# A change to a kernel

A Trainium2 kernel in Tile. Each change is traced through the code before it is run; then its result is given, and at the end why.

## The inputs

From the reference program:

~~~python
D_MODEL = 1024
BATCH = 1
SEQ = 512
DEPTH = 2
CTX_LEN = 256
GRID_W = 64
HEAD_DIM = 64
GROUP_HEADS = 4
GROUP_W = GROUP_HEADS * HEAD_DIM
N_MIXERS = 4
MIX_W = N_MIXERS * GROUP_W
MLA_Q_RANK = 256
MLA_KV_RANK = 128
MLA_NOPE = 64
MLA_ROPE = 32
MLA_V = 64
MLA_BLOCK = 128
RET_CHUNK = 128
NA_KR = 8
NA_KC = 16
SWA_KV_HEADS = 2
SWA_WINDOW = 128
SWA_BLOCK = 128
FFN_HIDDEN = ((8 * D_MODEL + 3 * 256 - 1) // (3 * 256)) * 256
ROPE_THETA = 10000.0
EPS = 1e-6
NEG_INF = -1e30
IN_SIZES = (MLA_Q_RANK, MLA_KV_RANK, MLA_ROPE,
            GROUP_W, GROUP_W, GROUP_W, GROUP_W, GROUP_W,
            GROUP_W, GROUP_W, GROUP_W,
            GROUP_W, SWA_KV_HEADS * HEAD_DIM, SWA_KV_HEADS * HEAD_DIM)
IN_W = sum(IN_SIZES)
IN_SPLIT = tuple(sum(IN_SIZES[:i + 1]) for i in range(len(IN_SIZES) - 1))
kernel_name = 'hybrid_parallel_head_flow_block'
_drawn_inputs = setup_inputs
def setup_inputs(seed: int = 0) -> dict:
    key = jax.random.key(seed)
    ks = jax.random.split(key, 24)
    f32 = jnp.float32
    nrm = lambda k, shape, s: jax.random.normal(k, shape, f32) * s
    H = GROUP_HEADS
    L = DEPTH
    base_decay = jnp.log(2.0 ** (5.0 + jnp.arange(H, dtype=f32)) - 1.0)
    return {
        'x': nrm(ks[0], (BATCH, SEQ, D_MODEL), 1.0),
        'c': nrm(ks[1], (BATCH, D_MODEL), 1.0),
        'ctx': nrm(ks[2], (BATCH, CTX_LEN, D_MODEL), 1.0),
        'c_ctx': nrm(ks[3], (D_MODEL,), 1.0),
        'ada_w': nrm(ks[4], (L, D_MODEL, 6 * D_MODEL), 0.5 * D_MODEL ** -0.5),
        'ada_b': nrm(ks[5], (L, 6 * D_MODEL), 0.02),
        'norm1_g': 1.0 + nrm(ks[6], (L, D_MODEL), 0.02),
        'w_in': nrm(ks[7], (L, D_MODEL, IN_W), D_MODEL ** -0.5),
        'mla_q_norm': 1.0 + nrm(ks[8], (L, MLA_Q_RANK), 0.02),
        'mla_w_uq': nrm(ks[9], (L, MLA_Q_RANK, H * (MLA_NOPE + MLA_ROPE)), MLA_Q_RANK ** -0.5),
        'mla_kv_norm': 1.0 + nrm(ks[10], (L, MLA_KV_RANK), 0.02),
        'mla_w_ukv': nrm(ks[11], (L, MLA_KV_RANK, H * (MLA_NOPE + MLA_V)), MLA_KV_RANK ** -0.5),
        'ret_decay': base_decay[None, None, :] + nrm(ks[12], (L, 2, H), 0.1),
        'na_rpb': nrm(ks[13], (L, H, 2 * NA_KR - 1, 2 * NA_KC - 1), 0.1),
        'swa_sink': nrm(ks[14], (L, H), 0.5),
        'w_out': nrm(ks[15], (L, MIX_W, D_MODEL), MIX_W ** -0.5),
        'norm2_g': 1.0 + nrm(ks[16], (L, D_MODEL), 0.02),
        'ffn_w1': nrm(ks[17], (L, D_MODEL, FFN_HIDDEN), D_MODEL ** -0.5),
        'ffn_w3': nrm(ks[18], (L, D_MODEL, FFN_HIDDEN), D_MODEL ** -0.5),
        'ffn_w2': nrm(ks[19], (L, FFN_HIDDEN, D_MODEL), FFN_HIDDEN ** -0.5),
        'final_norm_g': 1.0 + nrm(ks[20], (D_MODEL,), 0.02),
    }
def setup_inputs(seed=0):
    import zlib
    import numpy as np
    out = dict(_drawn_inputs(seed))
    spreads = {}
    factors = {'norm1_g': 6.781,
     'mla_q_norm': 8.0,
     'mla_w_uq': 2.804,
     'mla_kv_norm': 8.0,
     'na_rpb': 8.0,
     'swa_sink': 8.0,
     'norm2_g': 6.776,
     'final_norm_g': 2.95}
    for name, (base, spread) in spreads.items():
        noise = np.random.default_rng([zlib.crc32(name.encode()), seed]).standard_normal(out[name].shape)
        drawn = base * np.exp(spread * noise) if base else spread * noise
        out[name] = jnp.asarray(drawn.astype(out[name].dtype))
    for name, factor in factors.items():
        out[name] = (out[name] * factor).astype(out[name].dtype)
    return out
~~~

## The kernel

This version passes the check below. Parts that the changes do not touch are left out, as marked.

~~~python
import numpy as np
import concourse.bass as bass
import concourse.tile as tile
from concourse import mybir
F32 = mybir.dt.float32
F32R = mybir.dt.float32r
BF16 = mybir.dt.bfloat16
I32 = mybir.dt.int32
AF = mybir.ActivationFunctionType
ALU = mybir.AluOpType
AX = mybir.AxisListType
PSUM = bass.MemoryType.PSUM
DRAM = bass.MemoryType.DRAM
P = 128
D = 1024
NX, NY = 512, 256
NT = NX + NY
LAYERS = 2
HID = 2816
IN_W = 2976
EPS = 1e-6
RS1 = -8192.0
BIG = 1e30
H = 4
DR = 96
VT = ("sh1", "sc1", "g1", "sh2", "sc2", "g2")
# ... lines 27 to 30 left out
    def rope(hd):
        half = hd // 2
        n = half // 2
        inv = (f(10000.0) ** (-np.arange(0, half, 2, dtype=f) / f(half))).astype(f)
        out = np.zeros((2, NX, 2, 2, n), f)
        for i, pos in enumerate((row, col)):
            ang = (pos[:, None] * inv[None, :]).astype(f)
            c, s = np.cos(ang).astype(f), np.sin(ang).astype(f)
            out[0, :, i, 0], out[0, :, i, 1] = c, c
            out[1, :, i, 0], out[1, :, i, 1] = -s, s
        return out.reshape(2, 4, P, hd).transpose(2, 1, 0, 3).copy()
# ... lines 42 to 56 left out
    flip = -(i[:, None] == (i // 16 * 16 + 15 - i % 16)[None, :]).astype(f)
# ... lines 58 to 61 left out
CONST_SHAPES = {k: v.shape for k, v in shape_constants().items()}
def build(tc, I, out, opts=None):
    nc = tc.nc
    pe, act, dve, pool, sp = nc.tensor, nc.scalar, nc.vector, nc.gpsimd, nc.sync
    ctxs = []
    def open_pool(name, bufs=1, **kw):
        cm = tc.tile_pool(name=name, bufs=bufs, **kw)
        p = cm.__enter__()
        ctxs.append(cm)
        return p
    cp = open_pool("const")
    sb = open_pool("sb")
    pp = open_pool("ps", space=PSUM)
    dp = open_pool("dram", space=DRAM)
    BUFS = {"raw": 2, "wh": 4, "wl": 4, "b8": 6, "b3": 14, "xn": 2, "P": 2, "PT": 2, "ldq": 2, "ldr": 2,
# ... lines 77 to 79 left out
    def T(tag, shape, dt=F32, bufs=None):
        uid[0] += 1
        return sb.tile(list(shape), dt, tag=tag, name=f"{tag}_{uid[0]}", bufs=bufs or BUFS[tag])
    def S(tag, n, bufs=3):
        uid[0] += 1
        return sb.tile([P, n], F32, tag=tag, name=f"{tag}_{uid[0]}", bufs=bufs)
    PSB = {"g": 2, "u": 1, "s": 3, "t": 1, "o": 1}
    PSB.update((opts or {}).get("psb", {}))
    M1, M2, M3 = (opts or {}).get("m", ("u", "o", "u"))
    PRI = {}
    PRI.update((opts or {}).get("pri", {}))
    def pri(name):
        return tc.high_priority(PRI.get(name, 0))
    def PS(tag):
        uid[0] += 1
        return pp.tile([P, 512], F32, tag=tag, name=f"p{tag}_{uid[0]}", bufs=PSB[tag])
    def C(name, shape, dt=F32):
        return cp.tile(list(shape), dt, name=name)
    def DT(name, shape):
        return dp.tile(list(shape), F32, name=name)
    rr = {"lo": 0}
    def sub_lo(out, full, hi):
        rr["lo"] += 1
        eng = pool if rr["lo"] % 3 == 0 else dve
        eng.tensor_tensor(out, full, hi.bitcast(F32), op=ALU.subtract)
    ident = C("ident", [P, P])
    sT = C("sT", [P, 8, 32])
# ... lines 107 to 116 left out
    VROW = {}
    def vec_tile(i, srcs):
        a = T("nat", [P, P])
        r = 0
        for name, src in srcs:
            n = src.shape[0] // P
            VROW[name] = (i, r)
            sp.dma_start(a[r:r + n, :], src.rearrange("(k p) -> k p", p=P))
            r += n
        ps = PS("u")
        pe.transpose(ps[:, 0:r], a[0:r, :], ident[0:r, 0:r])
        dve.tensor_copy(vecs[i], ps[:, 0:r])
    def vec(name, k0=0, n=1):
        i, r = VROW[name]
        return vecs[i][:, r + k0:r + k0 + n]
# ... lines 132 to 148 left out
        sp.dma_start(sink, bass.AP(tensor=s.tensor, offset=s.offset, ap=[[0, P], [H, LAYERS], [1, H]]))
        pool.tensor_scalar(sinkn, sink, -1.0, 1.0, op0=ALU.mult, op1=ALU.mult)
    def rsqrt(a, n, nm):
        y = S("rs_y" + nm, n)
        u = S("rs_t" + nm, n)
        dve.tensor_scalar(y.bitcast(I32), a.bitcast(I32), 1, None, op0=ALU.logical_shift_right)
        dve.tensor_scalar(y.bitcast(I32), y.bitcast(I32), -1, 0x5F3759DF, op0=ALU.mult, op1=ALU.add)
        for _ in range(3):
            dve.tensor_tensor(u, y, y, op=ALU.mult)
            dve.scalar_tensor_tensor(u, u, -0.5, a, op0=ALU.mult, op1=ALU.mult)
            dve.scalar_tensor_tensor(y, u, 1.5, y, op0=ALU.add, op1=ALU.mult)
        return y
    def rsqrt1(a, nm):
        y = S("rs_y" + nm, 1)
        u = S("rs_t" + nm, 1)
        dve.tensor_scalar(y.bitcast(I32), a.bitcast(I32), 1, None, op0=ALU.logical_shift_right)
        dve.tensor_scalar(y.bitcast(I32), y.bitcast(I32), -1, 0x5F3759DF, op0=ALU.mult, op1=ALU.add)
        for c in (-3.0, -12.0, -768.0):
            dve.scalar_tensor_tensor(u, y, a, y, op0=ALU.mult, op1=ALU.mult)
            dve.scalar_tensor_tensor(y, u, c, y, op0=ALU.add, op1=ALU.mult)
        return y
    mod_d = [DT(f"mod_d{l}", [2, 6 * D]) for l in range(LAYERS)]
    modT = [C(f"modT{l}", [P, 2, 4, 8]) for l in range(LAYERS)]
    SLOT = {"sh1": 0, "sc1": 1, "sh2": 2, "sc2": 3}
    def mod_finish(l, v, s, k0, n):
        m = modT[l][:, s, SLOT[v], k0:k0 + n]
        b = vec("b%d" % l, VT.index(v) * 8 + k0, n)
        dve.tensor_tensor(m, m, b, op=ALU.add)
        if v[1] == "c":
            dve.scalar_tensor_tensor(m, m, 1.0, vec("g%s_%d" % (v[2], l), k0, n), op0=ALU.add, op1=ALU.mult)
    def ada_first(hf):
        if hf == 0:
            vec_tile(0, [("b0", I["ada_b"][0]), ("g1_0", I["norm1_g"][0]), ("g2_0", I["norm2_g"][0])])
        ps = PS("o")
        for k in range(8):
            for vi in range(2):
                w = T("qT" if (2 * k + vi) % 7 < 3 else "gate", [P, 512])
                c0 = vi * D + 512 * hf
                sp.dma_start(w, I["ada_w"][0, k * P:(k + 1) * P, c0:c0 + 512])
                g = 2 * vi + k % 2
                with tc.high_priority():
                    pe.matmul(ps[32 * g:32 * g + 32, :], sT[:, k, :], w, start=(k < 2), stop=(k > 5),
                              tile_position=(0, 32 * g))
        rt = T("nat", [P, 512])
        act.activation(rt, ps, AF.Copy)
        pt = PS("o").rearrange("p (a b) -> p a b", a=4)
        for b in range(4):
            pe.transpose(pt[:, b, :], rt[:, b * P:(b + 1) * P], ident)
        half_ = S("adah", 16, bufs=2).rearrange("p (a b c) -> p a b c", a=2, b=2)
        for vi in range(2):
            for s in range(2):
                dve.tensor_copy(half_[:, vi, s, :], pt[:, :, 32 * (2 * vi + 1) + s])
                dve.tensor_tensor(modT[0][:, s, vi, 4 * hf:4 * hf + 4], pt[:, :, 32 * (2 * vi) + s], half_[:, vi, s, :], op=ALU.add)
                mod_finish(0, ("sh1", "sc1")[vi], s, 4 * hf, 4)
    def ada_rest(l, vs, tag="u"):
        todo = [(v, k) for v in vs for k in range(8)]
        W = {}
        def load(i):
            if i < len(todo):
                v, k = todo[i]
                c0 = VT.index(v) * D
                W[i] = T("xn", [P, D])
                sp.dma_start(W[i], I["ada_w"][l, k * P:(k + 1) * P, c0:c0 + D])
        load(0)
        yield
        for i, (v, k) in enumerate(todo):
            load(i + 1)
            if k == 0:
                ps = PS(tag)[:, 0:256]
            w = W.pop(i)
            for g in range(4):
                pe.matmul(ps[32 * g:32 * g + 32, :], sT[:, k, :], w[:, 256 * g:256 * g + 256],
                          start=(k == 0), stop=(k == 7), tile_position=(0, 32 * g))
            if k == 7:
                ada_out(l, v, ps, tag)
            yield
    def ada_out(l, v, ps, tag):
        c0 = VT.index(v) * D
        rt = T("nat", [P, 256])
        if v[0] == "g":
            bt = T("nat", [P, 256])
            pool.memset(bt, 0.0)
            src = I["ada_b"][l, c0:c0 + D]
            for g in range(4):
                sp.dma_start(bt[32 * g:32 * g + 2, :],
                             bass.AP(tensor=src.tensor, offset=src.offset + 256 * g, ap=[[0, 2], [1, 256]]))
            dve.tensor_tensor(rt, ps, bt, op=ALU.add)
            for g in range(4):
                sp.dma_start(mod_d[l][:, c0 + 256 * g:c0 + 256 * g + 256], rt[32 * g:32 * g + 2, :])
        else:
            act.activation(rt, ps, AF.Copy)
            pt = PS(tag)[:, 0:256].rearrange("p (a b) -> p a b", a=2)
            for b in range(2):
                pe.transpose(pt[:, b, :], rt[:, b * P:(b + 1) * P], ident)
            for s in range(2):
                dve.tensor_copy(modT[l][:, s, SLOT[v]].rearrange("p (g b) -> p b g", b=2), pt[:, :, s::32])
                mod_finish(l, v, s, 0, 8)
    def gate_load(l, v):
        vi = VT.index(v)
        res = []
        for s in range(2 if l == 0 else 1):
            for b in range(2):
                t = T("gate", [P, 512])
                src = mod_d[l][s, vi * D + b * 512:vi * D + b * 512 + 512]
                sp.dma_start(t, src.partition_broadcast(P))
                res.append(t)
        return res
    def split_unit(raw_ap, shape):
        hi = T("wh", [P] + shape, F32R)
        lo = T("wl", [P] + shape, F32R)
        act.activation(hi, raw_ap, AF.Copy)
        sub_lo(lo, raw_ap, hi)
        return hi, lo
    def load_nat(w, c0, n, ks=range(8)):
        res = []
        v = w.rearrange("(k p) n -> p k n", p=P)
        for kh in range(ks[0], ks[-1] + 1, 4):
            raw = T("raw", [P, 4, n])
            sp.dma_start(raw, v[:, kh:kh + 4, c0:c0 + n])
            for u in range(0, 4, 2):
                hi, lo = split_unit(raw[:, u:u + 2, :], [2, n])
                for i in range(2):
                    res.append((hi[:, i, :], lo[:, i, :]))
        return res
    def mm3(ps, a, b, first, last):
        pe.matmul(ps, a[0], b[0], start=first, stop=False)
        pe.matmul(ps, a[0], b[1], start=False, stop=False)
        pe.matmul(ps, a[1], b[0], start=False, stop=last)
    def norm_stats(t, inplace=False):
        pcs = pieces(t)
        xn = T("P", [P, 768]) if inplace else T("xn", [P, D])
# ... lines 280 to 292 left out
    def norm_T(l, which, p, blks, hT, ks, tags=("s",)):
# ... lines 294 to 298 left out
        for i2, k2 in enumerate(ks):
            ps = PS(tags[i2 % len(tags)]).rearrange("p (a b) -> p a b", a=2)
            for k in range(2):
                for i in range(2):
                    pe.transpose(ps[:, k, i * P:(i + 1) * P], blks[i][k2 + k], ident)
            hf = T("nat", [P, 2, 256])
            for k in range(2):
                dve.tensor_scalar(hf[:, k], ps[:, k], modT[l][:, s, sc, k2 + k:k2 + k + 1],
                                  modT[l][:, s, sh, k2 + k:k2 + k + 1], op0=ALU.mult, op1=ALU.add)
            act.activation(hi[:, k2:k2 + 2, :], hf, AF.Copy)
            sub_lo(lo[:, k2:k2 + 2, :], hf, hi[:, k2:k2 + 2, :])
    def norm_pair(l, which, p, hT):
        norm_T(l, which, p, [norm_stats(2 * p), norm_stats(2 * p + 1)], hT, range(0, 8, 2))
    def hs(hT, t, k):
        hi, lo = hT[t // 2]
        o = (t % 2) * P
        return hi[:, k, o:o + P], lo[:, k, o:o + P]
    def nat_block(w, c0, n, hT, order, rng=None, filler=None, nf=0):
        W = load_nat(w, c0, n)
        for t in order:
            a, b = rng(t) if rng else (0, n)
            if a is None:
                continue
            ps = PS("g")
            for k in range(8):
                mm3(ps[:, a:b], hs(hT, t, k), (W[k][0][:, a:b], W[k][1][:, a:b]), k == 0, k == 7)
            for _ in range(nf):
                next(filler, None)
            yield t, ps
    def first_block(w, c0, n, hT, order, halves):
        PSs = [PS(x) for x in ("u", "g", "g", "s", "s", "s")]
        for hf in range(2):
            W = halves(hf) or load_nat(w, c0, n, range(4 * hf, 4 * hf + 4))
            for i, t in enumerate(order):
                for k in range(4):
                    mm3(PSs[i], hs(hT, t, 4 * hf + k), W[k], hf == 0 and k == 0, hf == 1 and k == 3)
        for i, t in enumerate(order):
            yield t, PSs[i]
    def swap(ap, g, n):
        return ap.rearrange("p (g h x d) -> p g h x d", g=g, h=2, x=2)[:, :, :, ::-1, :]
    def rope_mul(tab, t, i, g, hd):
        return tab[:, t:t + 1, i, :].to_broadcast([P, g, hd])
    def rope_swap(o5, i5, tab, t, g, hd):
        sn = tab[:, t:t + 1, 1, :].rearrange("p g (h x d) -> p g h x d", h=2, x=2)
        for x in range(2):
            dve.tensor_tensor(o5[:, :, :, x, :], i5[:, :, :, 1 - x, :],
                              sn[:, :, :, x, :].to_broadcast([P, g, 2, hd // 4]), op=ALU.mult)
    def rope(out, ps, g, hd, t, tab, kdup=None):
        tmp = T("rt", [P, g * hd])
        v3 = lambda x: x.rearrange("p (g d) -> p g d", g=g)
        v5 = lambda x: x.rearrange("p (g h x d) -> p g h x d", g=g, h=2, x=2)
        t1 = out[:, 0:g * hd]
        dve.tensor_tensor(v3(t1), v3(ps), rope_mul(tab, t, 0, g, hd), op=ALU.mult)
# ... lines 352 to 358 left out
    def attend_pv(Pm, nblk, vaps, dst):
        PT = T("PT", [P, nblk, P])
# ... lines 361 to 372 left out
    def attend_end(pv, sums):
        if len(sums.shape) == 3:
            t = S("sm", 4)
            dve.tensor_reduce(t, sums, axis=AX.X, op=ALU.add)
            sums = t
        rc = S("rc", 4)
        dve.reciprocal(rc, sums)
        o = T("o", [P, 256])
        dve.tensor_tensor(o.rearrange("p (h d) -> p h d", h=H), pv[:, 0:256].rearrange("p (h d) -> p h d", h=H),
                          rc.unsqueeze(2).to_broadcast([P, H, 64]), op=ALU.mult)
        return o
    def scores(ps, q, k):
        n = len(q)
        for i in range(n):
            pe.matmul(ps, q[i], k[i], start=(i == 0), stop=(i == n - 1))
    def soft_y(q_of, k_of, v_of, negsink=None, sk=None):
        pv = PS("o")
        sums = S("s2", 8).rearrange("p (h a) -> p h a", h=H)
        m = S("m4", 4)
        for hp in range(2):
            A = PS("s")
            for e in range(2):
                h = 2 * hp + e
                scores(A[:, 256 * e:256 * e + 256], q_of(h), k_of(h))
            mh = m[:, 2 * hp:2 * hp + 2]
            dve.tensor_reduce(mh, A.rearrange("p (h k) -> p h k", h=2), axis=AX.X, op=ALU.min)
            if negsink is not None:
                dve.tensor_tensor(mh, mh, negsink[:, 2 * hp:2 * hp + 2], op=ALU.min)
            for e in range(2):
                h = 2 * hp + e
                Pm = T("P", [P, 256])
                act.activation(Pm, A[:, 256 * e:256 * e + 256], AF.Exp, bias=m[:, h:h + 1], scale=-1.0,
                               accum_out=sums[:, h, 0:1])
                attend_pv(Pm, 2, v_of(h), pv[:, h * 64:(h + 1) * 64])
        if negsink is None:
            return attend_end(pv, sums[:, :, 0])
        es = S("es", 4)
        dve.tensor_tensor(es, m, sk, op=ALU.add)
        act.activation(sums[:, :, 1], es, AF.Exp)
        return attend_end(pv, sums)
    def dup(ap, n):
        return ap.rearrange("p (n d) -> p n d", n=n).unsqueeze(2).to_broadcast([P, n, 2, 64])
    def q_stack(src, scale):
        q = T("ldq", [P, H, 2, 64])
        for i in range(2):
            sp.dma_start(q[:, :, i, :], src.rearrange("t (h d) -> t h d", h=H))
        pt = PS("t")
        for h in range(H):
            pe.transpose(pt[:, h * P:(h + 1) * P], q[:, h].rearrange("p a d -> p (a d)"), ident)
        qa = T("qT", [P, H, P], F32R)
        qb = T("qT", [P, H, P], F32R)
        pv = pt.rearrange("p (a b) -> p a b", a=H)
        act.activation(qa, pv, AF.Copy, scale=scale)
        dve.scalar_tensor_tensor(qb, pv, scale, qa.bitcast(F32), op0=ALU.mult, op1=ALU.subtract)
        return lambda h: [qa[:, h, :], qb[:, h, :]]
    def k_stack(dst, kd, n, t, tag="u"):
        pt = PS(tag)
        for i in range(n):
            pe.transpose(pt[:, i * P:(i + 1) * P], kd[:, i].rearrange("p a d -> p (a d)"), ident)
        for i in range(n):
            d = dst[i][:, t * P:(t + 1) * P]
            act.activation(d, pt[:, i * P:(i + 1) * P], AF.Copy)
            dve.tensor_tensor(d[64:128], pt[64:128, i * P:(i + 1) * P], d[64:128].bitcast(F32), op=ALU.subtract)
# ... lines 436 to 438 left out
    def new_xres():
        X = [T("b3", [P, 768]) for _ in range(6)]
        Y = [T("b3", [P, 3, 256]) for _ in range(2)]
        return X, Y
    def pieces(t):
        X, Y = xres
        return [(X[t][:, :], 0, 768), (Y[t // 3][:, t % 3, :], 768, 1024)]
    def half(t, b):
        X, Y = xres
        if b == 0:
            return [(X[t][:, 0:512], 0, 512)]
        return [(X[t][:, 512:768], 0, 256), (Y[t // 3][:, t % 3, :], 256, 512)]
    def src_rows(t, xd):
        if t < 4:
            return xd[t * P:(t + 1) * P, :]
        return y_in[(t - 4) * P:(t - 3) * P, :]
    def load_xres(xd, tiles):
        for t in tiles:
            for ap, a, b in pieces(t):
                sp.dma_start(ap, src_rows(t, xd)[:, a:b])
# ... lines 459 to 490 left out
        for hf in range(2):
# ... lines 492 to 512 left out
    for l in range(LAYERS):
        last = l == LAYERS - 1
        ytiles = (4, 5)
        order = (4, 5, 0, 1, 2, 3) if l == 0 else (0, 1, 2, 3, 4, 5)
        w_in = I["w_in"][l]
        hT = hn
        if l > 0:
            for t in range(4):
                for ap, a, b in pieces(t):
                    sp.dma_start(x_d[t * P:(t + 1) * P, a:b], ap)
        o_d = DT(f"o_d{l}", [NT, D])
        q_d = DT(f"q_d{l}", [NT, 640])
        qn_d = DT(f"qn_d{l}", [NT, 256])
        r_d = DT(f"r_d{l}", [NT, 1280])
        v_d = DT(f"v_d{l}", [NX, 256])
        b_d = DT(f"b_d{l}", [1, 64 + 4 * 465 + 64])
        ntile = 4 if last else 6
        mT = {}
        def rows(t):
            return slice(t * P, (t + 1) * P)
        def hh(h):
            return slice(64 * (h % 2), 64 * (h % 2) + 64)
        def na_proj():
            zt = S("zt", 64, bufs=1)
            pool.memset(zt[0:1], 0.0)
            sp.dma_start(b_d[0:1, 0:64], zt[0:1])
            sp.dma_start(b_d[0:1, 64 + 1860:64 + 1860 + 64], zt[0:1])
            sp.dma_start(b_d[0, 64:64 + 1860].rearrange("(a h b) -> a h b", a=15, h=4), I["na_rpb"][l].rearrange("h a b -> a h b"))
            tb = [T("b3", [P, 8, 2, 48]) for _ in range(2)]
            def na_table():
                flip = T("nat", [P, P])
                sp.dma_start(flip, I["k_flip"])
                raw = T("raw", [P, 8, 4, 48])
                for r in range(8):
                    ap = bass.AP(tensor=b_d.tensor, offset=b_d.offset + 64 + (7 - r) * 124 - 16, ap=[[1, 16], [31, 32], [1, 48]])
                    sp.dma_start(raw[16 * r:16 * r + 16].rearrange("p k h j -> p (k h) j"), ap)
                for i in range(2):
                    for kh in range(0, 8, 4):
                        ps = PS("t")[:, 0:384].rearrange("p (k h j) -> p k h j", k=4, h=2)
                        pe.matmul(ps, flip, raw[:, kh:kh + 4, 2 * i:2 * i + 2, :], start=True, stop=True)
                        act.activation(tb[i][:, kh:kh + 4], ps, AF.Copy)
            kTn = [T("b3", [P, NT], F32R) for _ in range(H)]
            Vyn = T("b3", [P, 2, 256])
            if l == 0:
                blk = first_block(w_in, 1952, 512, hT, order, halves)
            else:
                blk = nat_block(w_in, 1952, 512, hT, order)
            for t, ps in blk:
                if l == 0 and t == order[0]:
                    late_consts()
                    decay_logs()
                kn = T("nat", [P, 512])
                act.activation(kn.rearrange("p (n a d) -> p n a d", n=H, a=2), dup(ps[:, 0:256], H), AF.Copy)
                k_stack(kTn, kn.rearrange("p (n a d) -> p n a d", n=H, a=2), H, t)
                vn = T("o", [P, 256])
                dve.tensor_copy(vn, ps[:, 256:512])
                if t < 4:
                    sp.dma_start(v_d[rows(t), :], vn)
                else:
                    pool.tensor_copy(Vyn[:, t - 4], vn)
            Vw = [T("b3", [P, 3, 256]) for _ in range(3)]
            W0 = (0, 8, 24, 32)
            for cb in range(4):
                for b in range(2):
                    i = cb * 2 + b
                    ap = v_d.rearrange("(r c) d -> r c d", c=64)[4 * b:4 * b + 4, W0[cb]:W0[cb] + 32, :]
                    sp.dma_start(Vw[i // 3][:, i % 3, :], ap)
            filler = ada_rest(0, ("g1", "sh2")) if l == 0 else iter(())
            for t, ps in nat_block(w_in, 1440, 512, hT, order, (lambda t: (0, 512) if (t < 4 or not last) else (None, None)),
                                   filler, 3):
                th = T("nat", [P, 512])
                act.activation(th[:, 0:256], ps[:, 0:256], AF.Tanh, scale=0.5)
                dve.scalar_tensor_tensor(th[:, 0:256], th[:, 0:256], 1.0, ps[:, 0:256], op0=ALU.add, op1=ALU.mult)
                act.activation(th[:, 256:512], ps[:, 256:512], AF.Copy)
                sp.dma_start(r_d[rows(t), 1024:1280], th[:, 0:256])
                if t < 4:
                    for r in range(2):
                        dst = bass.AP(tensor=qn_d.tensor, offset=qn_d.offset + (2 * t + r) * 4096, ap=[[32768, 4], [256, 16], [1, 256]])
                        sp.dma_start(dst, th[64 * r:64 * r + 64, 256:512])
                else:
                    sp.dma_start(qn_d[rows(t), :], th[:, 256:512])
            for _ in filler:
                pass
            na_table()
            def na_attn():
                for t in () if last else ytiles:
                    o = soft_y(q_stack(qn_d[rows(t), :], -0.125), lambda h: [kTn[h][:, NX:NT]] * 2,
                               lambda h: [Vyn[:, i, h * 64:(h + 1) * 64] for i in range(2)])
                    sp.dma_start(o_d[rows(t), 512:768], o)
                for cb in range(4):
                    et = (0, 1, 1, 2)[cb]
                    mo = (16, 8, 8, 0)[cb]
                    w0 = W0[cb]
                    qs_ = q_stack(qn_d[rows(cb), :], -0.125)
                    pv = PS("o")
                    sums = S("s4", 4)
                    for h in range(H):
                        A = PS("s")
                        kk = kTn[h][:, 0:NX].rearrange("p (r c) -> p r c", c=64)[:, :, w0:w0 + 32]
                        loc = A[:, 0:256]
                        q2 = qs_(h)
                        pe.matmul(loc, q2[0], kk, start=True, stop=False)
                        pe.matmul(loc, q2[1], kk, start=False, stop=False)
                        pe.matmul(loc, naone, namask[:, et:et + 1, :].to_broadcast([16, 8, 32]), start=False, stop=True)
                        scores(A[:, 256:512], q2, [kTn[h][:, NX:NT]] * 2)
                        m = S("m1", 1)
                        m2 = S("m1b", 1)
                        dve.tensor_reduce(m2, A[:, 256:512], axis=AX.X, op=ALU.min)
                        l3 = loc.rearrange("p (a b) -> p a b", a=8)
                        dve.tensor_tensor_reduce(l3, l3, tb[h // 2][:, :, h % 2, mo:mo + 32], 1.0, m2[:, 0:1],
                                                 ALU.add, ALU.min, m[:, 0:1])
                        Pm = T("P", [P, 512])
                        act.activation(Pm, A, AF.Exp, bias=m[:, 0:1], scale=-1.0, accum_out=sums[:, h:h + 1])
                        dsl = slice(h * 64, (h + 1) * 64)
                        vs = [Vw[(2 * cb + b) // 3][:, (2 * cb + b) % 3, dsl] for b in range(2)]
                        vs += [Vyn[:, b, dsl] for b in range(2)]
                        attend_pv(Pm, 4, vs, pv[:, dsl])
                    o = attend_end(pv, sums)
                    og = o_d[0:NX, 512:768].rearrange("(r c) d -> r c d", c=64)[:, 16 * cb:16 * cb + 16, :]
                    sp.dma_start(og, o)
            return na_attn
        def mla_proj():
# ... lines 635 to 709 left out
            def mla_attn(t):
# ... lines 711 to 729 left out
                for h in range(H):
                    m2 = S("m2", 2)
                    A = []
# ... lines 733 to 745 left out
        def swa_proj():
# ... lines 747 to 762 left out
            def swa_attn():
                for t in (0, 1, 2, 3) + (() if last else ytiles):
# ... lines 765 to 769 left out
                    else:
# ... lines 771 to 777 left out
                        for h in range(H):
                            A = PS("s")[:, 0:nl * P]
                            B = PS("s")[:, 0:256]
# ... lines 781 to 806 left out
        def ret_proj():
# ... lines 808 to 814 left out
            qdc = T("b3", [P, 2, 2, P])
            qd0 = T("nat", [P, 2, P])
            sp.dma_start(qd0, I["k_qdec"])
            for pr in range(2):
# ... lines 819 to 822 left out
            sp.dma_start(kd0, I["k_kdec"])
            for d in range(2):
                act.activation(kd[:, 4 * d:4 * d + 4], lg[:, l, 4 * d:4 * d + 4], AF.Exp, scale=kd0[:, d:d + 1])
            dve.tensor_scalar(kd, kd, 0.125, None, op0=ALU.mult)
            gC = S("gC", 4, bufs=1)
            act.activation(gC, lg[:, l, 8:12], AF.Exp, scale=float(P))
            filler = ada_rest(0, ("sc2", "g2")) if l == 0 else iter(())
            for t, ps in nat_block(w_in, 416, 512, hT, order, (lambda t: (0, 512) if (t < 4 or not last) else (256, 512)),
                                   filler, 3):
                nt = T("nat", [P, 512])
                a0 = 0 if (t < 4 or not last) else 256
                if t < 4:
                    rope(nt, ps, 8, 64, t, rope64)
                else:
                    act.activation(nt[:, a0:512], ps[:, a0:512], AF.Copy)
                sp.dma_start(r_d[rows(t), a0:512], nt[:, a0:512])
            Us = [T("b3", [P, 3, 256]) for _ in range(2)]
            for t, ps in nat_block(w_in, 928, 512, hT, order, (lambda t: (0, 512) if (t < 4 or not last) else (0, 256))):
                nt = T("nat", [P, 512])
                act.activation(nt[:, 0:256], ps[:, 0:256], AF.Copy)
                if t < 4 or not last:
                    act.activation(nt[:, 256:512], ps[:, 256:512], AF.Tanh, scale=0.5)
                    dve.scalar_tensor_tensor(nt[:, 256:512], nt[:, 256:512], 1.0, ps[:, 256:512], op0=ALU.add, op1=ALU.mult)
                    sp.dma_start(r_d[rows(t), 512:1024], nt)
                kn = T("o", [P, 256])
                sp.dma_start(kn, r_d[rows(t), 256:512])
                vd = T("rt", [P, 2, H, 64])
                for d in range(2):
                    pool.tensor_tensor(vd[:, d], nt[:, 0:256].rearrange("p (h e) -> p h e", h=H),
                                       kd[:, 4 * d:4 * d + 4].unsqueeze(2).to_broadcast([P, H, 64]), op=ALU.mult)
                pu = PS("u")
                for h in range(H):
                    pe.matmul(pu[hh(h), (h // 2) * P:(h // 2 + 1) * P], kn[:, h * 64:(h + 1) * 64], vd[:, :, h, :],
                              start=True, stop=True)
                act.activation(Us[t // 3][:, t % 3, :], pu[:, 0:256], AF.Copy)
            ST = [T("b3", [P, 3, 2, 2, 64]) for _ in range(2)]
# ... lines 859 to 870 left out
            def ret_chunk(t):
                qk = T("ldr", [P, 768])
                sp.dma_start(qk, r_d[rows(t), 0:768])
                gt = T("ldg", [P, 512])
                sp.dma_start(gt, r_d[rows(t), 768:1280])
                pt = PS("t")
                for i in range(4):
                    pe.transpose(pt[:, i * P:(i + 1) * P], qk[:, i * P:(i + 1) * P], ident)
                qkT = T("qT", [P, 4, P])
                act.activation(qkT, pt.rearrange("p (a b) -> p a b", a=4), AF.Copy)
                qd = T("rt", [P, 2, 2, P])
                for d in range(2):
                    pool.tensor_tensor(qd[:, :, d, :], qkT[:, 0:2, :], qdc[:, :, d, :], op=ALU.mult)
                at = [T("P", [P, H, P]) for _ in range(2)]
                for e in range(2):
                    ps = PS("s")
                    for i in range(2):
                        pe.matmul(ps[:, i * P:(i + 1) * P], qkT[64 * e:64 * e + 64, 2 + i, :], qkT[64 * e:64 * e + 64, i, :],
                                  start=True, stop=True)
                    for d in range(2):
                        dve.tensor_tensor(at[d][:, e::2, :], ps[:, 0:256].rearrange("p (h b) -> p h b", h=2),
                                          Dm[d][:, e::2, :], op=ALU.mult)
                po = [PS("s"), PS("s")]
                first = {4: 0, 5: 1}.get(t)
                for d in range(2):
                    for h in range(H):
                        pc = d * 128 + (h // 2) * 64
                        dst = po[h % 2][:, pc:pc + 64]
                        cross = first != d
                        pe.matmul(dst, at[d][:, h, :], qk[:, 512 + h * 64:512 + h * 64 + 64], start=True, stop=not cross)
                        if cross:
                            pe.matmul(dst, qd[hh(h), h // 2, d, :], ST[t // 3][hh(h), t % 3, h // 2, d, :], start=False, stop=True)
                sq = T("rt", [P, 2, 256])
                for e in range(2):
                    act.activation(sq[:, e], po[e][:, 0:256], AF.Square, scale=0.25)
                ms = S("ms8", 8, bufs=2)
                dve.tensor_reduce(ms, sq.rearrange("p e (g f) -> p (e g) f", g=4), axis=AX.X, op=ALU.add)
                dve.tensor_scalar(ms, ms, 4 * EPS, None, op0=ALU.add)
                r = rsqrt(ms, 8, "r")
                gv = gt.rearrange("p (g e f) -> p e g f", g=4, e=2)
                pool.tensor_tensor(gv, gv, r.rearrange("p (e g) -> p e g", e=2).unsqueeze(3).to_broadcast([P, 2, 4, 64]), op=ALU.mult)
                for e in range(2):
                    dve.tensor_tensor(gv[:, e], po[e][:, 0:256].rearrange("p (g f) -> p g f", g=4), gv[:, e], op=ALU.mult)
                o = T("o", [P, 256])
                pool.tensor_tensor(o, gt[:, 0:256], gt[:, 256:512], op=ALU.add)
                sp.dma_start(o_d[rows(t), 256:512], o)
            return ret_chunk
        def merge(t, o):
            p = t // 2
            if t % 2 == 0:
                mT[p] = (T("b8", [P, 8, 256], F32R), T("b8", [P, 8, 256], F32R))
            og = T("xn", [P, 768])
            sp.dma_start(og, o_d[rows(t), 256:1024])
            for half_ in (1, 0):
                ps = PS("t")
                for i in range(4):
                    k = half_ * 4 + i
                    src = o[:, k * P:(k + 1) * P] if k < 2 else og[:, (k - 2) * P:(k - 1) * P]
                    pe.transpose(ps[:, i * P:(i + 1) * P], src, ident)
                tsl = slice((t % 2) * P, (t % 2) * P + P)
                v = ps.rearrange("p (a b) -> p a b", a=4)
                hi = mT[p][0][:, 4 * half_:4 * half_ + 4, tsl]
                act.activation(hi, v, AF.Copy)
                dve.tensor_tensor(mT[p][1][:, 4 * half_:4 * half_ + 4, tsl], v, hi.bitcast(F32), op=ALU.subtract)
        if l == 0:
            blks = {}
            W0_ = []
            def halves(hf):
                ada_first(hf)
                if hf == 0:
                    W0_.append(load_nat(w_in, 1952, 512, range(4)))
                for p in (2, 0, 1):
                    if hf == 0:
                        if p != 2:
                            load_xres(x_in, (2 * p, 2 * p + 1))
                        blks[p] = [norm_stats(t, inplace=True) for t in (2 * p, 2 * p + 1)]
                    norm_T(0, 1, p, blks[p], hT, range(4 * hf, 4 * hf + 4, 2), ("t",))
                return W0_[0] if hf == 0 else None
        na_attn = na_proj()
        na_attn()
        swa_attn = swa_proj()
        swa_attn()
        ret_chunk = ret_proj()
        for t in range(ntile):
            ret_chunk(t)
        mla_attn = mla_proj()
        xd = x_in if l == 0 else x_d
        xres = new_xres()
        load_xres(xd, range(ntile))
        gates = gate_load(l, "g1")
        def gated_add(t, b, ps, gates, eng=pool):
            tm = T("nat", [P, 512])
            dve.tensor_tensor(tm, ps, gates[(0 if t < 4 else 2) + b], op=ALU.mult)
            for ap, a, c in half(t, b):
                eng.tensor_tensor(ap, ap, tm[:, a:c], op=ALU.add)
        merge(0, mla_attn(0))
        h2 = {}
        for b in range(2):
            W = load_nat(I["w_out"][l], b * 512, 512)
            for t in range(ntile):
                if b == 0 and t + 1 < ntile:
                    o = mla_attn(t + 1)
                ps = PS("g")
                for k in range(8):
                    mm3(ps, hs(mT, t, k), W[k], k == 0, k == 7)
                gated_add(t, b, ps, gates, dve if b else pool)
                if b == 0 and t + 1 < ntile:
                    merge(t + 1, o)
                if b == 1 and t % 2:
                    norm_pair(l, 2, t // 2, h2)
        gates = gate_load(l, "g2")
        ntok = ntile * P
        v1 = I["ffn_w1"][l].rearrange("(k p) n -> p k n", p=P)
        v3 = I["ffn_w3"][l].rearrange("(k p) n -> p k n", p=P)
        ada_todo = ada_rest(1, VT, "u") if l == 0 else iter(())
        hn = {}
        def ffn_done(t):
            if last:
                final_norm(t)
            elif t % 2:
                norm_pair(l + 1, 1, t // 2, hn)
        def steps(n):
            for _ in range(n):
                next(ada_todo, None)
        for g in range(11):
            c0 = g * 256
            def tr_units(v):
                raw = T("raw", [P, 8, 256])
                sp.dma_start(raw, v[:, :, c0:c0 + 256])
                us = [split_unit(raw[:, 4 * u:4 * u + 4, :], [4, 256]) for u in range(2)]
                return lambda k, j: (us[k // 4][0][:, k % 4, j * P:(j + 1) * P], us[k // 4][1][:, k % 4, j * P:(j + 1) * P])
            s1 = [T("P", [P, ntok]) for _ in range(2)]
# ... lines 1003 to 1006 left out
            def ffn_up(W, p):
                for j in range(2):
                    ps = PS("s")
                    for k in range(8):
                        mm3(ps[:, 0:256], W(k, j), (h2[p][0][:, k], h2[p][1][:, k]), k == 0, k == 7)
                    sl = slice(p * 256, (p + 1) * 256)
                    if W is W1:
                        act.activation(s1[j][:, sl], ps[:, 0:256], AF.Silu)
                        continue
                    dve.tensor_tensor(s1[j][:, sl], ps[:, 0:256], s1[j][:, sl], op=ALU.mult)
                    act.activation(gh[j][:, sl], s1[j][:, sl], AF.Copy)
                    sub_lo(gl[j][:, sl], s1[j][:, sl], gh[j][:, sl])
            np_ = ntile // 2
            early = np_ - 1 if g == 0 else np_
            for W in (W1, W3):
                for p in range(early):
                    ffn_up(W, p)
                steps(2)
            for p in range(early, np_):
                ffn_up(W1, p)
                ffn_up(W3, p)
            raw = T("raw", [P, 2, D])
            sp.dma_start(raw, I["ffn_w2"][l, c0:c0 + 256, :].rearrange("(k p) n -> p k n", p=P))
            w2 = [split_unit(raw[:, j], [D]) for j in range(2)]
            for t in range(ntile):
                for b in range(2):
                    ps = PS("g")
                    for j in range(2):
                        mm3(ps, (gh[j][:, rows(t)], gl[j][:, rows(t)]),
                            (w2[j][0][:, b * 512:(b + 1) * 512], w2[j][1][:, b * 512:(b + 1) * 512]), j == 0, j == 1)
                    gated_add(t, b, ps, gates, dve if g == 10 else pool)
                if t == 3:
                    steps(1)
                if g == 10:
                    ffn_done(t)
        for _ in ada_todo:
            pass
    for cm in reversed(ctxs):
        cm.__exit__(None, None, None)
_INS = ['x', 'c', 'ctx', 'c_ctx', 'ada_w', 'ada_b', 'norm1_g', 'w_in', 'mla_q_norm', 'mla_w_uq', 'mla_kv_norm',
        'mla_w_ukv', 'ret_decay', 'na_rpb', 'swa_sink', 'w_out', 'norm2_g', 'ffn_w1', 'ffn_w3', 'ffn_w2',
        'final_norm_g']
def kernel(**inputs):
# ... lines 1050 to 1056 left out
    for name, a in named.items():
        arrays[f"in_{name}_dram"] = a
        args[name] = nc.dram_tensor(f"in_{name}_dram", a.shape, mybir.dt.from_np(a.dtype), kind="ExternalInput").ap()
    out = nc.dram_tensor("out_0_dram", (NX, D), F32, kind="ExternalOutput").ap()
# ... lines 1061 to 1065 left out
~~~

## The check

Each version is built for the chip and then run in the instruction-level simulator with its race detector on. The run must end, and the outputs must be finite and agree with the reference within bounds. A version can fail by a data race, a semaphore race, a deadlock, NaN or inf, wrong values, a read of memory that it has not written, or a refusal by the build. The simulator fills memory that was never written with NaN and refuses most reads of bytes that still belong to an earlier tile. Tile gives a tile its slot at its first write; tiles of one tag take their slots in the order in which the code first writes them, while other ready work may be reordered; a deadlock over slots is found when the kernel is built.

## Change 1, to the kernel above

~~~diff
--- before.py
+++ after.py
@@ -322,8 +322,8 @@
             ps = PS("g")
             for k in range(8):
                 mm3(ps[:, a:b], hs(hT, t, k), (W[k][0][:, a:b], W[k][1][:, a:b]), k == 0, k == 7)
-            for _ in range(nf):
-                next(filler, None)
+                if nf and k % (8 // nf) == 8 // nf - 1:
+                    next(filler, None)
             yield t, ps
     def first_block(w, c0, n, hT, order, halves):
         PSs = [PS(x) for x in ("u", "g", "g", "s", "s", "s")]
@@ -539,18 +539,23 @@
             sp.dma_start(b_d[0:1, 64 + 1860:64 + 1860 + 64], zt[0:1])
             sp.dma_start(b_d[0, 64:64 + 1860].rearrange("(a h b) -> a h b", a=15, h=4), I["na_rpb"][l].rearrange("h a b -> a h b"))
             tb = [T("b3", [P, 8, 2, 48]) for _ in range(2)]
+            traw = []
+            def na_table_load():
+                for kh in range(2):
+                    raw = T("PT", [P, 4, 4, 48])
+                    traw.append(raw)
+                    for r in range(8):
+                        ap = bass.AP(tensor=b_d.tensor, offset=b_d.offset + 64 + (7 - r + 4 * kh) * 124 - 16,
+                                     ap=[[1, 16], [31, 16], [1, 48]])
+                        sp.dma_start(raw[16 * r:16 * r + 16].rearrange("p k h j -> p (k h) j"), ap)
             def na_table():
                 flip = T("nat", [P, P])
                 sp.dma_start(flip, I["k_flip"])
-                raw = T("raw", [P, 8, 4, 48])
-                for r in range(8):
-                    ap = bass.AP(tensor=b_d.tensor, offset=b_d.offset + 64 + (7 - r) * 124 - 16, ap=[[1, 16], [31, 32], [1, 48]])
-                    sp.dma_start(raw[16 * r:16 * r + 16].rearrange("p k h j -> p (k h) j"), ap)
                 for i in range(2):
-                    for kh in range(0, 8, 4):
+                    for kh in range(2):
                         ps = PS("t")[:, 0:384].rearrange("p (k h j) -> p k h j", k=4, h=2)
-                        pe.matmul(ps, flip, raw[:, kh:kh + 4, 2 * i:2 * i + 2, :], start=True, stop=True)
-                        act.activation(tb[i][:, kh:kh + 4], ps, AF.Copy)
+                        pe.matmul(ps, flip, traw[kh][:, :, 2 * i:2 * i + 2, :], start=True, stop=True)
+                        act.activation(tb[i][:, 4 * kh:4 * kh + 4], ps, AF.Copy)
             kTn = [T("b3", [P, NT], F32R) for _ in range(H)]
             Vyn = T("b3", [P, 2, 256])
             if l == 0:
@@ -570,6 +575,7 @@
                     sp.dma_start(v_d[rows(t), :], vn)
                 else:
                     pool.tensor_copy(Vyn[:, t - 4], vn)
+            na_table_load()
             Vw = [T("b3", [P, 3, 256]) for _ in range(3)]
             W0 = (0, 8, 24, 32)
             for cb in range(4):
@@ -577,9 +583,9 @@
                     i = cb * 2 + b
                     ap = v_d.rearrange("(r c) d -> r c d", c=64)[4 * b:4 * b + 4, W0[cb]:W0[cb] + 32, :]
                     sp.dma_start(Vw[i // 3][:, i % 3, :], ap)
-            filler = ada_rest(0, ("g1", "sh2")) if l == 0 else iter(())
+            filler = ada0
             for t, ps in nat_block(w_in, 1440, 512, hT, order, (lambda t: (0, 512) if (t < 4 or not last) else (None, None)),
-                                   filler, 3):
+                                   filler, 2):
                 th = T("nat", [P, 512])
                 act.activation(th[:, 0:256], ps[:, 0:256], AF.Tanh, scale=0.5)
                 dve.scalar_tensor_tensor(th[:, 0:256], th[:, 0:256], 1.0, ps[:, 0:256], op0=ALU.add, op1=ALU.mult)
@@ -591,9 +597,8 @@
                         sp.dma_start(dst, th[64 * r:64 * r + 64, 256:512])
                 else:
                     sp.dma_start(qn_d[rows(t), :], th[:, 256:512])
-            for _ in filler:
-                pass
-            na_table()
+                if t == order[-3]:
+                    na_table()
             def na_attn():
                 for t in () if last else ytiles:
                     o = soft_y(q_stack(qn_d[rows(t), :], -0.125), lambda h: [kTn[h][:, NX:NT]] * 2,
@@ -826,9 +831,9 @@
             dve.tensor_scalar(kd, kd, 0.125, None, op0=ALU.mult)
             gC = S("gC", 4, bufs=1)
             act.activation(gC, lg[:, l, 8:12], AF.Exp, scale=float(P))
-            filler = ada_rest(0, ("sc2", "g2")) if l == 0 else iter(())
+            filler = ada0
             for t, ps in nat_block(w_in, 416, 512, hT, order, (lambda t: (0, 512) if (t < 4 or not last) else (256, 512)),
-                                   filler, 3):
+                                   filler, 2):
                 nt = T("nat", [P, 512])
                 a0 = 0 if (t < 4 or not last) else 256
                 if t < 4:
@@ -932,6 +937,7 @@
                 hi = mT[p][0][:, 4 * half_:4 * half_ + 4, tsl]
                 act.activation(hi, v, AF.Copy)
                 dve.tensor_tensor(mT[p][1][:, 4 * half_:4 * half_ + 4, tsl], v, hi.bitcast(F32), op=ALU.subtract)
+        ada0 = ada_rest(0, ("g1", "sh2", "sc2")) if l == 0 else iter(())
         if l == 0:
             blks = {}
             W0_ = []
@@ -953,6 +959,8 @@
         ret_chunk = ret_proj()
         for t in range(ntile):
             ret_chunk(t)
+        for _ in ada0:
+            pass
         mla_attn = mla_proj()
         xd = x_in if l == 0 else x_d
         xres = new_xres()
@@ -978,11 +986,13 @@
                     merge(t + 1, o)
                 if b == 1 and t % 2:
                     norm_pair(l, 2, t // 2, h2)
-        gates = gate_load(l, "g2")
+        gates = gate_load(l, "g2") if l else None
         ntok = ntile * P
         v1 = I["ffn_w1"][l].rearrange("(k p) n -> p k n", p=P)
         v3 = I["ffn_w3"][l].rearrange("(k p) n -> p k n", p=P)
-        ada_todo = ada_rest(1, VT, "u") if l == 0 else iter(())
+        ada_todo = iter(())
+        if l == 0:
+            ada_todo = ada_rest(0, ("g2",))
         hn = {}
         def ffn_done(t):
             if last:
@@ -1018,10 +1028,16 @@
                     sub_lo(gl[j][:, sl], s1[j][:, sl], gh[j][:, sl])
             np_ = ntile // 2
             early = np_ - 1 if g == 0 else np_
+            if l == 0 and g == 1:
+                ada_todo = ada_rest(1, VT)
             for W in (W1, W3):
                 for p in range(early):
                     ffn_up(W, p)
-                steps(2)
+                    steps(1 + (g == 0))
+            if gates is None:
+                for _ in ada_todo:
+                    pass
+                gates = gate_load(l, "g2")
             for p in range(early, np_):
                 ffn_up(W1, p)
                 ffn_up(W3, p)
@@ -1035,8 +1051,6 @@
                         mm3(ps, (gh[j][:, rows(t)], gl[j][:, rows(t)]),
                             (w2[j][0][:, b * 512:(b + 1) * 512], w2[j][1][:, b * 512:(b + 1) * 512]), j == 0, j == 1)
                     gated_add(t, b, ps, gates, dve if g == 10 else pool)
-                if t == 3:
-                    steps(1)
                 if g == 10:
                     ffn_done(t)
         for _ in ada_todo:
~~~

### Trace

1. The diff in order, without judgement.
   - `nat_block`: filler steps move inside the k loop.
   - `na_proj`: `na_table_load` fills two `PT` tiles `[P, 4, 4, 48]` from `b_d`. `na_table` reads them through PSUM `t`.
   - `na_table_load()` is called after the first block. `na_table()` is called at `t == order[-3]`. The filler drain after the loop is removed.
   - `na_proj` and `ret_proj`: both fillers become `ada0`, with `nf` = 2.
   - `ada0 = ada_rest(0, ("g1", "sh2", "sc2"))` touches `xn` (2 slots), `nat`, PSUM `u` (1 bank), `modT` and `mod_d`. Its drain stands after the `ret_chunk` loop.
   - FFN: `g2` of layer 0 is computed in g=0, and its gates are loaded late. Layer 1's ada starts at g=1, with steps inside the p loop.

2. `nat_block`. With nf=2, `8 // nf` is 4, so steps fall at k=3 and k=7. With nf=0 the `and` stops before the division. A step at k=3 issues matmuls into `u` while the `g` group is open. The Trainium skill, on PSUM, says `first_mm` clears bits of its own bank and quadrants only. `u` and `g` are separate tiles padded to a bank, so the open sum in `g` survives.

3. Table addresses. The old read was `(7 - r) * 124` plus k\*124 + h\*31, k from 0 to 7. The new one adds `4 * kh * 124` and takes 16 steps of 31, that is k = 0..3 by h = 0..3. The lowest address is r=7, kh=0: 64 - 16 = 48. The highest is r=0, kh=1: 64 + 1364 - 16 + 15 + 465 + 47 = 1939, under the 1988 elements of `b_d`. The zero pads and the body are written by DMAs issued earlier in `na_proj`, on the tracked tile `b_d`. The destination `p (k h) j` is 16 x 16 x 48. The matmul moves 4\*2\*48 = 384 columns, and `tb[i][:, 4 * kh:4 * kh + 4]` takes the same rows as before. The addresses hold.

4. Are the two `PT` slots released before attention needs them? Layer 0 has `order[-3]` = 1. Layer 1 has `order[-3]` = 3, and its range function skips only 4 and 5, so t=3 is yielded. `na_table()` runs in both layers, before `na_attn()`. Nothing printed between load and use takes a `PT` tile. A tile is 768 floats, 3072 bytes. The largest block count of `attend_pv` lies in unprinted lines, so the tag's growth cannot be formed.

5. Counting `ada0`. `todo` has 24 entries, and there is one extra `yield` after `load(0)`, so 25 calls finish the work. The na loop of layer 0 makes 6 x 2 = 12 calls: call 1 only loads, calls 2 to 12 run i = 0..10. The first ret loop makes 12 more, running i = 11..22. i = 23 is left for `for _ in ada0: pass`, after `ret_proj` and all six chunks.

6. Which PSUM tiles are open at those boundaries? `if k == 0: ps = PS(tag)[:, 0:256]` opens at i = 0, 8 and 16, and the tile is read only in `ada_out` at i = 7, 15 and 23. After the na loop, i=10 leaves the `sh2` tile open in `u` with five steps to come. After the ret loop, i=22 leaves the `sc2` tile open with one step to come. `PSB` gives `u` one slot. Before the change, the filler of `na_proj` was drained there. In `ret_proj` 18 calls covered the 17 needed, so no ada tile of `u` was open across another user.

7. Who takes `u` in between? The second ret loop has `pu = PS("u")` for each of six tiles, before the drain. `pu` for the first tile must wait for the `sc2` tile's release. That needs matmul i=23 and then `act.activation(rt, ps, AF.Copy)` in `ada_out`.

8. Could ready work be reordered to break the wait? Matmul i=23 needs `W[23]`, loaded by `load(i + 1)` at i=22, and `sT`. It can be taken early. The copy needs `rt = T("nat", [P, 256])`, and tiles of a tag are first written in code order. Six `nt = T("nat", [P, 512])` of the second ret loop precede it, so all six must be written first and a seventh slot be found.

9. Can those six pass while `pu` is blocked? Each `nt` is read by `pool.tensor_tensor(vd[:, d], nt[:, 0:256]...)` into `vd = T("rt", ...)`. Each `vd` is read by the `pu` matmuls. The first `vd` tiles fill the `rt` tag and are never freed, since their reader waits for `u`. With R slots in `rt`, `nt` number R+1 to 6 keep their slots. The copy then needs 6 - R + 1 `nat` slots: five if R is 2. The `nat` and `rt` counts are in the unprinted lines 77 to 79. With small counts the cycle closes: `pu` waits for the `sc2` tile, whose copy waits for a `nat` slot, held by an `nt` waiting for a `vd` slot, held for `pu`. If nothing is hoisted, matmul i=23 itself stands behind the `pu` matmuls and the cycle closes whatever the counts.

10. The first boundary has the same shape. The `sh2` tile stays in `u` through `na_attn`, `swa_proj`, `swa_attn` and the start of `ret_proj`. `k_stack` defaults to `tag="u"`, but the lines of `swa_proj` are unprinted, so its use is not settled. The `sh2` copy's `rt` also comes behind `qd0`, the `nt` tiles of ret's first two trips and any `nat` tiles of `swa_proj`. This is a second opportunity for the same cycle.

11. `xn` over the same span. `W[11]` and later `W[23]` stay in one of two slots. The printed `xn` users, `merge` and non-inplace `norm_stats`, come after the drain. No cycle shows there.

12. FFN of layer 0. `g2` needs 9 calls. g=0 has `early` = 2, so 2 x 2 x 2 = 8 calls, and the `gates is None` branch finishes the rest before `gate_load(l, "g2")`. `mod_d` is therefore written before it is read, and the first `gated_add` comes after. `steps` reads the rebound `ada_todo` through its closure. Layer 1 needs 49 calls; g = 1..10 give 6 each, so it ends within g=9, before `norm_pair(l + 1, 1, ...)` at g=10. No printed FFN line takes `u` in between.

13. `g1`, `sh2` and `sc2` of layer 0 are finished by the drain before `gate_load(l, "g1")` and `norm_pair(l, 2, ...)`. Values agree if the build ends.

14. Weighing: data paths, addresses and counts of steps hold, and dependency tracking leaves no race in view. The one fault met is the single `u` bank left open across `pu = PS("u")`, with its release queued behind `nat` tiles that wait on `pu`. Only generous unprinted slot counts together with deep reordering would avoid it. The forecast is a slot deadlock found at build.

Verdict before the run: it deadlocks (chance of passing: 13 in 100).

### Result

The version deadlocked.

~~~text
DeadlockException: Deadlock detected!
Tile gC_2449_13701 (needed by I-13702, InstActivation from kernel.py::833) is waiting for a slot of tag 'gC' of pool 'sb' (bufs=1); all of that tag's slots are held by gC_626_2746.
Tile wh_628_2750 (needed by I-2752, InstActivation from kernel.py::259) is waiting for a slot of tag 'wh' of pool 'sb' (bufs=4); all of that tag's slots are held by wh_390_1769, wh_392_1773, wh_395_1779, wh_397_1783.
Tile pu_401_1817 (needed by I-1818, InstMatmult from kernel.py::431) is waiting for a slot of tag 'u' of pool 'ps' (bufs=1); all of that tag's slots are held by pu_206_1128.
Tile raw_670_3036 (needed by I-3037, InstDMACopy from kernel.py::267) is waiting for a slot of tag 'raw' of pool 'sb' (bufs=2); all of that tag's slots are held by raw_627_2748, raw_632_2758.
Tile kd_2447_13695 (needed by I-13698, InstActivation from kernel.py::830) is waiting for a slot of tag 'kd' of pool 'sb' (bufs=1); all of that tag's slots are held by kd_624_2740.
Tile nat_410_1928 (needed by I-1930, InstTensorTensor from kernel.py::351) is waiting for a slot of tag 'nat' of pool 'sb' (bufs=3); all of that tag's slots are held by nat_400_1812, nat_403_1849, nat_406_1886.
Tile pg_417_1987 (needed by I-1988, InstMatmult from kernel.py::274) is waiting for a slot of tag 'g' of pool 'ps' (bufs=2); all of that tag's slots are held by pg_409_1903, pg_413_1945.
Tile xn_654_2915 (needed by I-2916, InstDMACopy from kernel.py::211) is waiting for a slot of tag 'xn' of pool 'sb' (bufs=2); all of that tag's slots are held by xn_646_2861, xn_649_2888.
If the tiles on a line above must be live at the same time, raise bufs= for their tag or give some of them another tag.
  line 1075, in kernel: with _tile.TileContext(nc) as tc:
~~~

## Why change 1 failed

Another version passed the same check. Against the failing version (the hunks that bear on the fault; 3 others are left out):

~~~diff
--- before.py
+++ after.py
@@ -583,9 +585,9 @@
                     i = cb * 2 + b
                     ap = v_d.rearrange("(r c) d -> r c d", c=64)[4 * b:4 * b + 4, W0[cb]:W0[cb] + 32, :]
                     sp.dma_start(Vw[i // 3][:, i % 3, :], ap)
-            filler = ada0
+            filler = ada_rest(0, ("g1", "sh2"), "gate", 4) if l == 0 else iter(())
             for t, ps in nat_block(w_in, 1440, 512, hT, order, (lambda t: (0, 512) if (t < 4 or not last) else (None, None)),
-                                   filler, 2):
+                                   filler, 8):
                 th = T("nat", [P, 512])
                 act.activation(th[:, 0:256], ps[:, 0:256], AF.Tanh, scale=0.5)
                 dve.scalar_tensor_tensor(th[:, 0:256], th[:, 0:256], 1.0, ps[:, 0:256], op0=ALU.add, op1=ALU.mult)
@@ -599,6 +601,8 @@
                     sp.dma_start(qn_d[rows(t), :], th[:, 256:512])
                 if t == order[-3]:
                     na_table()
+            for _ in filler:
+                pass
             def na_attn():
                 for t in () if last else ytiles:
                     o = soft_y(q_stack(qn_d[rows(t), :], -0.125), lambda h: [kTn[h][:, NX:NT]] * 2,
@@ -831,9 +835,9 @@
             dve.tensor_scalar(kd, kd, 0.125, None, op0=ALU.mult)
             gC = S("gC", 4, bufs=1)
             act.activation(gC, lg[:, l, 8:12], AF.Exp, scale=float(P))
-            filler = ada0
+            filler = ada_rest(0, ("sc2", "g2"), "gate", 4) if l == 0 else iter(())
             for t, ps in nat_block(w_in, 416, 512, hT, order, (lambda t: (0, 512) if (t < 4 or not last) else (256, 512)),
-                                   filler, 2):
+                                   filler, 8):
                 nt = T("nat", [P, 512])
                 a0 = 0 if (t < 4 or not last) else 256
                 if t < 4:
@@ -841,6 +845,8 @@
                 else:
                     act.activation(nt[:, a0:512], ps[:, a0:512], AF.Copy)
                 sp.dma_start(r_d[rows(t), a0:512], nt[:, a0:512])
+            for _ in filler:
+                pass
             Us = [T("b3", [P, 3, 256]) for _ in range(2)]
             for t, ps in nat_block(w_in, 928, 512, hT, order, (lambda t: (0, 512) if (t < 4 or not last) else (0, 256))):
                 nt = T("nat", [P, 512])
@@ -937,7 +943,6 @@
                 hi = mT[p][0][:, 4 * half_:4 * half_ + 4, tsl]
                 act.activation(hi, v, AF.Copy)
                 dve.tensor_tensor(mT[p][1][:, 4 * half_:4 * half_ + 4, tsl], v, hi.bitcast(F32), op=ALU.subtract)
-        ada0 = ada_rest(0, ("g1", "sh2", "sc2")) if l == 0 else iter(())
         if l == 0:
             blks = {}
             W0_ = []
@@ -959,8 +964,6 @@
         ret_chunk = ret_proj()
         for t in range(ntile):
             ret_chunk(t)
-        for _ in ada0:
-            pass
         mla_attn = mla_proj()
         xd = x_in if l == 0 else x_d
         xres = new_xres()
~~~

The build stops on slots. `ada0` has one generator for `("g1", "sh2", "sc2")`, and nf=2 gives it only 12 calls in the layer 0 loop of `na_proj`. The first call only loads; the other 11 run i = 0..10, so the `sh2` tile opened at i=8 stays in `u` (bufs=1) when the loop ends.

The rest of `sh2` is issued in `ret_proj`. Counting uids there, xn_646 and xn_649 are W[16] and W[17], so the `sh2` matmuls up to i=15 were taken early. What remained was `act.activation(rt, ps, AF.Copy)` in `ada_out`, whose `rt` is a `nat` tile named far later.

Before it, a transpose of `k_stack` needs pu_401, while `u` is held by pu_206, by this count the `sh2` tile. Since nat_400, 403 and 406 fill the three `nat` slots, nat_410 (the first multiply of `rope`) waits. These are likely the left-out `swa_proj`. Tiles of one tag are first written in code order, so the `sh2` copy's `rt` stands behind nat_410, and pu_206 is never released. The `wh`, `raw`, `g`, `xn`, `kd` and `gC` lines follow.

The repair makes one `filler` per phase, drained by `for _ in filler: pass` before any other user of `u`. Each is offered 6 x 8 = 48 calls in its loop. The hunk that gives `ada_rest` its two new arguments is not printed, so the calls it needs cannot be counted here, but the drain finishes whatever is left. That cures the cycle.

On a chip. The build stops while the instructions are being ordered, so no program exists and nothing reaches a chip.

The trace in hindsight. Steps 5 and 6 decided it, by the count that leaves `sh2` open with five steps to come, and step 8 gave the `nat` ordering that locks it.
Step 14 is false on the place: "The one fault met is the single `u` bank left open across `pu = PS("u")`". The message names a `k_stack` transpose, with pu_206 open from the first boundary, which step 10 had kept only as "a second opportunity".
Step 9 rested on unprinted slot counts; the message gives `nat` 3. Whether `rt` would also have locked in the second ret loop is not run. Step 10's doubt, whether `u` is used before the `sh2` copy, is settled: it is. The passing version has neither fault, since both fillers are drained before `k_stack` and `pu`.

To carry over. When a generator that holds a tile of a one-slot tag is spread over several phases, count its calls at each phase end, and check that no other user of that tag comes before the tile's last reader, whose own output slot may queue behind that user's.
